# A change to a kernel

A Trainium2 kernel in Tile. Each change is traced through the code before it is run; then its result is given, and at the end why.

## The inputs

From the reference program:

~~~python
D_MODEL = 1024
BATCH = 1
SEQ = 1024
DEPTH = 2
N_MIXERS = 2
N_MLSTM_LAYERS = (DEPTH + N_MIXERS - 1) // N_MIXERS
N_ATTN_LAYERS = DEPTH // N_MIXERS
MLSTM_HEADS = 4
MLSTM_QK_DIM = D_MODEL // (2 * MLSTM_HEADS)
MLSTM_V_DIM = D_MODEL // MLSTM_HEADS
MLSTM_CHUNK = 128
MLSTM_N_GATES = 4 * MLSTM_HEADS
MLSTM_IN_WIDTH = 2 * MLSTM_HEADS * MLSTM_QK_DIM + 2 * D_MODEL + MLSTM_N_GATES
FGATE_BIAS_LO = 3.0
FGATE_BIAS_HI = 6.0
ATTN_HEAD_DIM = 64
ATTN_Q_HEADS = D_MODEL // ATTN_HEAD_DIM
ATTN_KV_HEADS = 4
ATTN_GROUP = ATTN_Q_HEADS // ATTN_KV_HEADS
WINDOW = 128
ATTN_BLOCK = 128
ATTN_IN_WIDTH = (ATTN_Q_HEADS + 2 * ATTN_KV_HEADS) * ATTN_HEAD_DIM
ROPE_THETA = 10000.0
D_FF = -(-(8 * D_MODEL) // (3 * 256)) * 256
EPS = 1e-6
kernel_name = "bidir_mlstm_swa_hybrid_trunk"
_drawn_inputs = setup_inputs
def setup_inputs(seed: int = 0) -> dict:
    key = jax.random.key(seed)
    ks = jax.random.split(key, 16)
    f32 = jnp.float32
    def w(k, shape, fan_in):
        return jax.random.normal(k, shape, f32) * (fan_in ** -0.5)
    x = jax.random.normal(ks[0], (BATCH, SEQ, D_MODEL), f32)
    positions = jnp.broadcast_to(jnp.arange(SEQ, dtype=jnp.int32), (BATCH, SEQ))
    norm_mix_w = 1.0 + 0.02 * jax.random.normal(ks[1], (DEPTH, D_MODEL), f32)
    norm_ffn_w = 1.0 + 0.02 * jax.random.normal(ks[2], (DEPTH, D_MODEL), f32)
    norm_final_w = 1.0 + 0.02 * jax.random.normal(ks[3], (D_MODEL,), f32)
    mlstm_w_in = w(ks[4], (N_MLSTM_LAYERS, D_MODEL, MLSTM_IN_WIDTH), D_MODEL)
    fbias = jnp.linspace(FGATE_BIAS_LO, FGATE_BIAS_HI, MLSTM_HEADS, dtype=f32)
    base = jnp.stack([jnp.zeros_like(fbias), fbias, jnp.zeros_like(fbias), fbias], axis=0)
    mlstm_b_gate = (base[None] + 0.1 * jax.random.normal(ks[5], (N_MLSTM_LAYERS, 4, MLSTM_HEADS), f32)
                    ).reshape(N_MLSTM_LAYERS, MLSTM_N_GATES)
    mlstm_norm_w = 1.0 + 0.02 * jax.random.normal(ks[6], (N_MLSTM_LAYERS, D_MODEL), f32)
    mlstm_w_out = w(ks[7], (N_MLSTM_LAYERS, D_MODEL, D_MODEL), D_MODEL)
    attn_w_in = w(ks[8], (N_ATTN_LAYERS, D_MODEL, ATTN_IN_WIDTH), D_MODEL)
    attn_sink = 0.5 * jax.random.normal(ks[9], (N_ATTN_LAYERS, ATTN_Q_HEADS), f32)
    attn_w_out = w(ks[10], (N_ATTN_LAYERS, ATTN_Q_HEADS * ATTN_HEAD_DIM, D_MODEL), ATTN_Q_HEADS * ATTN_HEAD_DIM)
    ffn_w_in = w(ks[11], (DEPTH, D_MODEL, 2 * D_FF), D_MODEL)
    ffn_w_out = w(ks[12], (DEPTH, D_FF, D_MODEL), D_FF)
    return {"x": x, "positions": positions, "norm_mix_w": norm_mix_w, "norm_ffn_w": norm_ffn_w,
            "norm_final_w": norm_final_w, "mlstm_w_in": mlstm_w_in, "mlstm_b_gate": mlstm_b_gate,
            "mlstm_norm_w": mlstm_norm_w, "mlstm_w_out": mlstm_w_out, "attn_w_in": attn_w_in,
            "attn_sink": attn_sink, "attn_w_out": attn_w_out, "ffn_w_in": ffn_w_in,
            "ffn_w_out": ffn_w_out}
def setup_inputs(seed=0):
    import zlib
    import numpy as np
    out = dict(_drawn_inputs(seed))
    spreads = {}
    factors = {'norm_ffn_w': 2.905,
     'norm_final_w': 8.987,
     'mlstm_norm_w': 4.691,
     'attn_sink': 64.0,
     'attn_w_in': 2.725,
     'attn_w_out': 2.731}
    for name, (base, spread) in spreads.items():
        noise = np.random.default_rng([zlib.crc32(name.encode()), seed]).standard_normal(out[name].shape)
        drawn = base * np.exp(spread * noise) if base else spread * noise
        out[name] = __import__('jax').numpy.asarray(drawn.astype(out[name].dtype))
    for name, factor in factors.items():
        out[name] = (out[name] * factor).astype(out[name].dtype)
    return out
~~~

## The kernel

This version passes the check below. Parts that the changes do not touch are left out, as marked.

~~~python
import math
from contextlib import ExitStack, contextmanager
from fractions import Fraction
import numpy as np
import concourse.bass as bass
import concourse.tile as tile
from concourse import mybir
from concourse._compat import with_exitstack
from concourse.masks import make_identity
F32 = mybir.dt.float32
F32R = mybir.dt.float32r
I32 = mybir.dt.int32
AF = mybir.ActivationFunctionType
ALU = mybir.AluOpType
PSUM = bass.MemoryType.PSUM
DRAM = bass.MemoryType.DRAM
P = 128
S = 1024
D = 1024
KT = D // P
HALF = 512
NH = 4
DV = 256
VX = DV + 2
NC = 8
DFF = 2816
NF = DFF // P
EPS = 1e-6
NEG = -3.0e38
SLAB = 2 * S
N_SLABS = 21
FF_CHUNKS = ((0, 5), (5, 10), (10, 16), (16, 22))
NQ = 19
MAGIC = 12582912.0
TWO_PI = 6.283185307179586
def _pieces(n, bits):
    rest = Fraction("6.28318530717958647692528676655900576839433879875021164194988918461563281257")
    out = []
    for _ in range(n):
        step = Fraction(2) ** (math.floor(math.log2(float(rest))) - bits + 1)
        q = (rest / step).__floor__() * step
        out.append(float(q))
        rest -= q
    return out
def weave(main, fill=()):
    n = 0
    for i, m in enumerate(main):
        m()
        while n < len(fill) * (i + 1) // len(main):
            fill[n]()
            n += 1
def three(pairs):
    return [(l[a], r[b]) for a, b in ((0, 0), (0, 1), (1, 0)) for l, r in pairs]
class Trunk:
    def __init__(self, ctx, tc, h):
        self.tc, self.nc, self.h = tc, tc.nc, h
        self.n = 0
        pool = lambda name, bufs: ctx.enter_context(tc.tile_pool(name=name, bufs=bufs))
# ... lines 59 to 61 left out
        dram = ctx.enter_context(tc.tile_pool(name="keep", bufs=1, space=DRAM))
        self.ykeep = [dram.tile([P, SLAB], F32, name=f"ykeep{i}") for i in range(6)]
        self.gkeep = dram.tile([4, NH, S], F32, name="gkeep")
        self.xkeep = dram.tile([P, KT, S], F32, name="xkeep")
        self.rkeep = dram.tile([4, 64, P], F32, name="rkeep")
        self.bounce = [dram.tile([4, 4, 32, S], F32, name=f"bounce{i}") for i in range(5)]
        self.pending = None
        self.cut_tiles = []
        self.tiles = self.feed(self.sources())
    def nm(self, s):
        self.n += 1
        return f"{s}_{self.n}"
    @contextmanager
    def phase(self, name, n_t2, banks):
        tc = self.tc
        with tc.tile_pool(name=name, bufs=2) as tmp:
            with tc.tile_pool(name=name + "p", bufs=2, space=PSUM) as ps:
                self.tmp, self.n_t2, self.ps, self.banks = tmp, n_t2, ps, banks
                yield
    def slab(self, dtype=F32):
        return self.sl.tile([P, SLAB], dtype, name=self.nm("slab"), tag="slab")
    def t(self, shape, dtype, tag, bufs):
        return self.tmp.tile(shape, dtype, name=self.nm(tag), tag=tag, bufs=bufs)
    def t2(self, dtype=F32):
        return self.t([P, HALF], dtype, "t2", self.n_t2)
    def bank(self, tag):
        return self.ps.tile([P, HALF], F32, name=self.nm(tag), tag=tag, bufs=self.banks[tag])
    def setup(self):
        nc, c = self.nc, self.const
        self.nw = c.tile([P, 6, KT], F32, name="nw")
        nc.scalar.dma_start(self.nw, self.h["norms"])
        self.ident = c.tile([P, P], F32, name="ident")
        make_identity(nc, self.ident)
        self.ones = c.tile([P, P], F32, name="ones")
        nc.vector.memset(self.ones, 1.0)
        self.mhalf = c.tile([P, NC], F32, name="mhalf")
        nc.vector.memset(self.mhalf, -0.5)
    def sources(self):
        h = self.h
        out = [(h["m_gate"], P)]
        out += [(h["m_in"][u], D) for u in range(3 * NH)]
        out += [(h["m_out"][u], D) for u in range(4)]
        ffn = [[], []]
        for i in range(2):
            for f0, f1 in FF_CHUNKS:
                ffn[i] += [(h["ffn_in"][i, f], D) for f in range(f0, f1)]
                ffn[i] += [(h["ffn_out"][i, dp, :, 2 * f0 * P:2 * f1 * P], (f1 - f0) * P) for dp in range(KT // 2)]
        att = [(h["a_in"][u], D) for u in range(6)] + [(h["a_out"][u], D) for u in range(4)]
        return out + ffn[0] + att + ffn[1]
    def feed(self, srcs):
        def load(i):
            raw = self.slab()
            self.nc.sync.dma_start(raw[:, :srcs[i][0].shape[-1]], srcs[i][0])
            return raw
        nxt = load(0)
        for i, (src, cols) in enumerate(srcs):
            raw, n = nxt, src.shape[-1]
            for o in range(0, n, cols):
                if o + cols == n and i + 1 < len(srcs):
                    nxt = load(i + 1)
                yield raw[:, o:o + cols], cols
    def cut(self, dst=None):
        nc = self.nc
        r, n = next(self.tiles)
        if dst is None:
            hi = self.wp.tile([P, D], F32R, name=self.nm("wh"), tag="wh", bufs=2)
            lo = self.wp.tile([P, D], F32R, name=self.nm("wl"), tag="wl", bufs=2)
        else:
            hi, lo = dst[:, :n], dst[:, n:2 * n]
        nc.scalar.activation(hi[:, :n], r, AF.Copy)
        nc.gpsimd.tensor_tensor(lo[:, :n], r, hi[:, :n].bitcast(F32), op=ALU.subtract)
        return hi, lo
    def w(self):
        return self.cut_tiles.pop() if self.cut_tiles else self.cut()
    def ahead(self):
        if not self.cut_tiles:
            self.cut_tiles.append(self.cut())
    def split(self, hi, lo, src, eng=None):
        self.nc.scalar.activation(hi, src, AF.Copy)
        (eng or self.nc.vector).tensor_tensor(lo, src, hi.bitcast(F32), op=ALU.subtract)
    def split_scaled(self, hi, lo, src, scale):
        self.nc.scalar.activation(hi, src, AF.Copy, scale=scale)
        self.nc.vector.scalar_tensor_tensor(
            lo, src, scale, hi.bitcast(F32), op0=ALU.mult, op1=ALU.subtract
        )
    def mm3(self, out, pairs, start=True, stop=True):
        jobs = three(pairs)
        for i, (l, r) in enumerate(jobs):
            self.nc.tensor.matmul(
                out, lhsT=l, rhs=r,
                start=start and i == 0, stop=stop and i == len(jobs) - 1,
            )
    def product(self, pairs, done, n, rows=P, cols=HALF):
        st = {}
        def part(i):
            if i == 0:
                p = pairs()
                st["ps"] = self.bank("mm")[:rows, :cols]
                st["jobs"] = three(p[:-1]) + three(p[-1:])
            jobs = st["jobs"]
            for j in range(len(jobs) * i // n, len(jobs) * (i + 1) // n):
                l, r = jobs[j]
                self.nc.tensor.matmul(st["ps"], lhsT=l, rhs=r, start=j == 0, stop=j == len(jobs) - 1)
            if i == n - 1:
                done(st["ps"])
        return [lambda i=i: part(i) for i in range(n)]
    def load_x(self, src):
        self.x = [self.slab() for _ in range(4)]
        for half in range(2):
            o = slice(half * HALF, (half + 1) * HALF)
            for j in range(4):
                self.nc.sync.dma_start(
                    self.x[j].rearrange("p (k t) -> p k t", k=2)[:, :, o], src[:, 2 * j:2 * j + 2, o]
                )
    def xv(self, d, half):
        o = (d % 2) * S + half * HALF
        return self.x[d // 2][:, o:o + HALF]
    def norm_begin(self, which, final=False):
        self.which = which
        self.seen = [0, 0]
        self.final = final
        self.R = self.const.tile([P, S], F32, name=self.nm("R"), tag="R", bufs=1)
        self.rcol = self.const.tile([P, NC], F32, name=self.nm("rcol"), tag="rcol", bufs=1)
        if not final:
            self.hn = [[self.slab(F32R) for _ in range(4)] for _ in range(2)]
    def hnv(self, k, half):
        o = (k % 2) * S + half * HALF
        return self.hn[0][k // 2][:, o:o + HALF], self.hn[1][k // 2][:, o:o + HALF]
    def norm_split(self, d, half):
        self.split_scaled(*self.hnv(d, half), self.xv(d, half), self.nw[:, self.which, d:d + 1])
    def norm_square(self, d, half, eng=None):
        nc = self.nc
        x, acc = self.xv(d, half), self.Rv(half)
        n = self.seen[half]
        self.seen[half] += 1
        if n == 0:
            nc.scalar.activation(acc, x, AF.Square)
            return
        sq = self.t2()
        nc.scalar.activation(sq, x, AF.Square)
        eng = nc.vector if n == KT - 1 else eng or nc.gpsimd
        eng.tensor_tensor(acc, acc, sq, op=ALU.add)
    def norm_add(self, d, half):
        if not self.final:
            self.norm_split(d, half)
        self.norm_square(d, half)
    def rsqrt(self, out, ss, n, tag, w):
        nc = self.nc
        v = self.t([P, w], F32, tag + "v", 2)
        g = self.t([P, w], F32, tag + "g", 2)
        nc.vector.tensor_scalar(v, ss, 1.0 / n, EPS, op0=ALU.mult, op1=ALU.add)
        nc.gpsimd.tensor_tensor(out, v, self.mhalf[:, :w], op=ALU.pow)
        for _ in range(2):
            nc.vector.scalar_tensor_tensor(g, out, -0.5, out, op0=ALU.mult, op1=ALU.mult)
            nc.vector.tensor_tensor(g, g, v, op=ALU.mult)
            nc.vector.scalar_tensor_tensor(out, g, 1.5, out, op0=ALU.add, op1=ALU.mult)
    def norm_sums(self, half):
        nc = self.nc
        pss = self.bank("mx")
        acc = self.Rv(half)
        for j in range(4):
            nc.tensor.matmul(
                pss[:, j:j + 1], lhsT=acc[:, j * P:(j + 1) * P], rhs=self.ones[:, 0:1], start=True, stop=True
            )
        self.rsqrt(self.rcol[:, half * 4:half * 4 + 4], pss[:, 0:4], D, "n", 4)
    def norm_rows(self, half):
        nc = self.nc
        dg = self.t2()
        for j in range(4):
            c = half * 4 + j
            nc.vector.tensor_scalar(dg[:, j * P:(j + 1) * P], self.ident, self.rcol[:, c:c + 1], None, op0=ALU.mult)
        rb = self.bank("mx")
        nc.tensor.matmul(rb, lhsT=self.ones, rhs=dg, start=True, stop=True)
        nc.scalar.activation(self.Rv(half), rb, AF.Copy)
    def norm_out(self, half):
        nc = self.nc
        for k in range(KT):
            f = self.t2()
            w = self.nw[:, self.which, k:k + 1]
            if k % 3 == 2:
                nc.scalar.activation(f, self.xv(k, half), AF.Copy, scale=w)
                nc.gpsimd.tensor_tensor(f, f, self.Rv(half), op=ALU.mult)
            else:
                nc.vector.scalar_tensor_tensor(
                    f, self.xv(k, half), w, self.Rv(half), op0=ALU.mult, op1=ALU.mult
                )
            nc.sync.dma_start(self.h["out"][:, k, half * HALF:(half + 1) * HALF], f)
    def norm_end(self):
        sums = lambda: [self.norm_sums(half) for half in range(2)]
        rows = lambda: [self.norm_rows(half) for half in range(2)]
        self.pending = [sums, rows]
    def settle(self):
        if self.pending:
            self.pending.pop(0)()
    def Rv(self, half):
        return self.R[:, half * HALF:(half + 1) * HALF]
    def dense_pairs(self, w, half, m=P):
        hi, lo = w
        return [((hi[:, k * m:(k + 1) * m], lo[:, k * m:(k + 1) * m]), self.hnv(k, half)) for k in range(KT)]
    def dense(self, w, half, m=P):
        box = []
        for f in self.product(lambda: self.dense_pairs(w, half, m), box.append, 1, rows=m):
            f()
        return box[0]
    def v_parts(self, box, c, done):
        half, o = c // 4, (c % 4) * P
        def pairs():
            if c == 0:
                box["w"] = [self.w(), self.w()]
            out = []
            for k in range(KT):
                x, w = self.hnv(k, half), box["w"][k // 4]
                e = (k % 4) * DV
                out.append(((x[0][:, o:o + P], x[1][:, o:o + P]), (w[0][:, e:e + DV], w[1][:, e:e + DV])))
            return out
        return self.product(pairs, done, 4, cols=DV)
    def ffn(self, i, which, final=False, between=None, spill=None):
        nc = self.nc
        def gate(f, half, pg, pu, ht):
            s = self.t2()
            nc.vector.tensor_tensor(s, pg, self.Rv(half), op=ALU.mult)
            nc.scalar.activation(s, s, AF.Silu)
            nc.gpsimd.tensor_tensor(s, s, self.Rv(half), op=ALU.mult)
            nc.vector.tensor_tensor(s, s, pu, op=ALU.mult)
            o = half * HALF
            self.split(ht[:, o:o + HALF], ht[:, S + o:S + o + HALF], s)
        for ci, (f0, f1) in enumerate(FF_CHUNKS):
            last = ci == len(FF_CHUNKS) - 1
            nk = f1 - f0
            hs = []
            if ci == 1 and between:
                between()
            for f in range(f0, f1):
                wg, wu = self.w(), self.w()
                ht = self.slab(F32R)
                hs.append(ht)
                for half in range(2):
                    pg = self.dense(wg, half)
                    self.settle()
                    if half == 1:
# ... lines 302 to 347 left out
            if last:
                self.norm_end()
    def out_pair(self, ys, last=False):
        nc = self.nc
        st = {}
        def piece(d, half):
            def pairs():
                if d % 2 == 0 and half == 0:
                    st["w"] = self.w()
                if d % 2 == 1 and half == 0:
                    self.ahead()
                w = st["w"]
                c = (d % 2) * HALF
                return [
                    (
                        (w[0][:, c + (2 * j + k) * P:c + (2 * j + k + 1) * P], w[1][:, c + (2 * j + k) * P:c + (2 * j + k + 1) * P]),
                        (y[half][:, k * HALF:(k + 1) * HALF], y[half][:, S + k * HALF:S + (k + 1) * HALF]),
                    )
                    for j, y in enumerate(ys) for k in range(2)
                ]
            def done(po):
                x = self.xv(d, half)
                nc.vector.tensor_tensor(x, x, po, op=ALU.add)
                if last:
                    self.norm_add(d, half)
            return self.product(pairs, done, 6)
        return sum((piece(d, half) for d in range(KT) for half in range(2)), [])
    def take_back(self, kept, y):
        raw = self.slab()
        self.nc.sync.dma_start(raw, kept)
        def halves():
            for half in range(2):
                t = self.slab(F32R)
                for j in range(2):
                    o = j * HALF
                    self.split(
                        t[:, o:o + HALF], t[:, S + o:S + o + HALF],
                        raw[:, j * S + half * HALF:j * S + (half + 1) * HALF], self.nc.vector if j else self.nc.gpsimd,
                    )
                y.append(t)
        return halves
    def gates(self):
        nc, h, c = self.nc, self.h, self.rows_pool
        V, A, T = nc.vector, nc.scalar, nc.tensor
        w = self.w()
        bg = c.tile([16, 1], F32, name="bg")
        A.dma_start(bg, h["bgate"])
        rows = self.rows_pool.tile([P, SLAB], F32R, name="rows")
        nc.gpsimd.memset(rows.bitcast(F32), 0.0)
        E = self.t2()[:, :P]
        V.memset(E, 0.0)
        for base in (0, -64):
            nc.gpsimd.affine_select(
                out=E, in_=E, pattern=[[-1, P]], compare_op=ALU.not_equal, fill=1.0,
                base=base, channel_multiplier=1,
            )
        self.sel = c.tile([P, P], F32R, name="sel")
        V.tensor_copy(self.sel, E)
        gr = self.slab()
        Q = 64
        ps = [self.dense(w, half, 16) for half in range(2)]
        yield
        for half in range(2):
            d = gr[:16, half * HALF:(half + 1) * HALF]
            V.tensor_tensor(d, ps[half], self.Rv(half)[:16], op=ALU.mult)
            V.tensor_scalar(d, d, bg, None, op0=ALU.add)
        A.dma_start(self.gkeep.rearrange("k h s -> (k h) s"), gr[:16, :S])
        tl = self.slab()
        gi = iter(range(16))
        tile_ = lambda: (lambda o: tl[:Q, o * P:(o + 1) * P])(next(gi))
        I, F, a, e, z, z2, p, b, M, it = (tile_() for _ in range(10))
        for dst, j in ((F, 2), (I, 0)):
            nc.sync.dma_start(dst, self.gkeep[j:j + 2].rearrange("d h (c l) -> (d h c) l", l=P))
        yield
        V.scalar_tensor_tensor(a, F, -1.0, F, op0=ALU.mult, op1=ALU.max)
        A.activation(e, a, AF.Exp, scale=-1.0)
        V.tensor_scalar(a, e, 2.0, None, op0=ALU.add)
        V.reciprocal(z2, a)
        V.tensor_tensor(z, e, z2, op=ALU.mult)
        V.tensor_tensor(z2, z, z, op=ALU.mult)
# ... lines 428 to 430 left out
        V.scalar_tensor_tensor(p, p, 1.0, z, op0=ALU.add, op1=ALU.mult)
        V.tensor_scalar(F, F, 0.0, None, op0=ALU.min)
        V.scalar_tensor_tensor(F, p, -2.0, F, op0=ALU.mult, op1=ALU.add)
        def scan(out, d0, d1, op0, op1):
            V.tensor_tensor_scan(out[0:32], d0[0:32], d1[0:32], NEG if op1 == ALU.max else 0.0, op0=op0, op1=op1)
            V.tensor_tensor_scan(
                out[32:Q][:, ::-1], d0[32:Q][:, ::-1], d1[32:Q][:, ::-1],
                NEG if op1 == ALU.max else 0.0, op0=op0, op1=op1,
            )
# ... lines 440 to 444 left out
        sm = c.tile([Q, 6], F32, name="msmall")
        bl, cl, am, mp, ml, nml = (sm[:, j:j + 1] for j in range(6))
        for src, dst in ((b, bl), (cm, cl)):
            V.tensor_copy(dst[0:32], src[0:32, P - 1:P])
            V.tensor_copy(dst[32:Q], src[32:Q, 0:1])
        V.tensor_tensor(am, bl, cl, op=ALU.add)
# ... lines 451 to 470 left out
        V.tensor_tensor(ml, mp, cl, op=ALU.max)
        V.tensor_scalar(nml, ml, -1.0, None, op0=ALU.mult)
        V.tensor_scalar(M, cm, mp, None, op0=ALU.max)
# ... lines 474 to 488 left out
        V.tensor_tensor(e, b, M, op=ALU.add)
# ... lines 490 to 494 left out
        self.col = c.tile([P, 3, Q], F32, name="col")
# ... lines 496 to 501 left out
        self.sp = c.tile([P, Q], F32, name="sp")
        V.tensor_copy(self.sp, pd[:, :Q])
    def cidx(self, c, d, hh):
        return 32 * d + hh * NC + c
    def m_in(self, hh, t):
        nc, h = self.nc, self.h
        V, A = nc.vector, nc.scalar
        st = {}
        def feature(unit, w, half):
            dst = lambda: t["qk" if unit == 0 else "so"][:, w * S + half * HALF:w * S + (half + 1) * HALF]
            def pairs():
                if w == 0 and half == 0:
                    t["qk" if unit == 0 else "so"] = self.slab()
                if half == 0:
                    st["w"] = self.w()
                else:
                    self.ahead()
                return self.dense_pairs(st["w"], half)
            def done(ps):
                if unit == 0 and w == 0:
                    V.scalar_tensor_tensor(
                        dst(), ps, 128.0 ** -0.5, self.Rv(half), op0=ALU.mult, op1=ALU.mult
                    )
                else:
                    V.tensor_tensor(dst(), ps, self.Rv(half), op=ALU.mult)
                if unit:
                    A.activation(dst(), dst(), AF.Sigmoid)
            return self.product(pairs, done, 8)
        def value(c):
            def done(ps):
                if c == 0:
                    vx = t["vx"] = [
                        self.sl.tile([P, NC, VX], F32R, name=self.nm("vx"), tag="slab") for _ in range(2)
                    ]
                    for i, val in ((0, 1.0), (1, 0.0)):
                        V.memset(vx[i][:, :, DV:DV + 1].bitcast(F32), val)
                        V.memset(vx[i][:, :, DV + 1:VX].bitcast(F32), 0.0)
                vx = t["vx"]
                self.split_scaled(vx[0][:, c, :DV], vx[1][:, c, :DV], ps, self.rcol[:, c:c + 1])
            return self.v_parts(st, c, done)
        fs = sum((feature(u, w, half) for u in range(2) for w in range(2) for half in range(2)), [])
        return fs, sum((value(c) for c in range(NC)), [])
    def m_mix(self, hh, st, keep):
        nc = self.nc
        V, A, G, T = nc.vector, nc.scalar, nc.gpsimd, nc.tensor
        y = []
        def scores(half):
            if half == 0:
                st["s"] = [self.slab(F32R) for _ in range(2)]
            pst = self.bank("mx")
            q, k = st["qk"][:, :S], st["qk"][:, S:]
            for cc in range(4):
                c = half * 4 + cc
                T.matmul(
                    pst[:, cc * P:(cc + 1) * P], lhsT=k[:, c * P:(c + 1) * P],
                    rhs=q[:, c * P:(c + 1) * P], start=True, stop=True,
                )
            for d in range(2):
                r = 32 * d + hh
                pm = self.bank("pk")
                T.matmul(
                    pm, lhsT=self.sel[:, r:r + 1].broadcast_to([P, P]),
                    rhs=self.nM[:, half * HALF:(half + 1) * HALF], start=True, stop=True,
                )
                w = self.t2()
                for cc in range(4):
                    c = half * 4 + cc
# ... lines 569 to 580 left out
                o = d * HALF
                self.split(t[:, o:o + HALF], t[:, S + o:S + o + HALF], w, G)
        def prep(d, j):
            half = j ^ d
# ... lines 585 to 588 left out
            o = d * HALF
            pi = self.bank("pn")
            T.matmul(
                pi, lhsT=self.sel[:, r:r + 1].broadcast_to([P, P]),
                rhs=self.it[:, half * HALF:(half + 1) * HALF], start=True, stop=True,
            )
            f = self.t2()
            V.tensor_tensor(f, q[:, half * HALF:(half + 1) * HALF], pi, op=ALU.mult)
            self.split(st["q"][:, o:o + HALF], st["q"][:, S + o:S + o + HALF], f, V)
            pk = self.bank("pk")
            for cc in range(4):
                c = half * 4 + cc
                T.transpose(pk[:, cc * P:(cc + 1) * P], k[:, c * P:(c + 1) * P], self.ident)
            f = self.t2()
            V.tensor_tensor(
                f.rearrange("p (c e) -> p c e", c=4), pk.rearrange("p (c e) -> p c e", c=4),
                self.col[:, 1, self.cidx(4 * half, d, hh):self.cidx(4 * half, d, hh) + 4].unsqueeze(2).broadcast_to([P, 4, P]), op=ALU.mult,
            )
            self.split(st["k"][:, o:o + HALF], st["k"][:, S + o:S + o + HALF], f, G)
        cp = [None, None]
        prev = [None, None]
        def part(t, d, cc):
            o = d * HALF + cc * P
            return t[:, o:o + P], t[:, S + o:S + o + P]
        def state(s, d):
            c = s if d == 0 else NC - 1 - s
            vx = st["vx"]
            prev[d] = cp[d]
            if s == NC - 1:
                return
            if s == 0 and d == 0:
                st["c"] = [self.t([P, VX], F32, f"cf{i}", 1) for i in range(2)]
            cf = st["c"][d]
            pk = self.bank("pk")
            self.mm3(pk[:, :VX], [(part(st["k"], d, c % 4), (vx[0][:, c], vx[1][:, c]))])
            if s == 0:
                V.tensor_copy(cf, pk[:, :VX])
# ... lines 626 to 629 left out
            cp[d] = (self.t([P, VX], F32R, "cp", 6), self.t([P, VX], F32R, "cp", 6))
            self.split(*cp[d], cf, G)
        def step(s, d):
            if s == 0 and d == 0:
# ... lines 634 to 656 left out
        def scale():
            st["rs"] = self.t([P, NC], F32, "rs", 2)
            self.rsqrt(st["rs"], st["ss"], DV, "m", NC)
        def finish(half, dv):
# ... lines 661 to 673 left out
            V.scalar_tensor_tensor(
                f, pt, self.nw[:, 5, 2 * hh + dv:2 * hh + dv + 1],
                so[:, dv * S + half * HALF:dv * S + (half + 1) * HALF], op0=ALU.mult, op1=ALU.mult,
            )
            if keep is None:
                o = dv * HALF
                self.split(y[half][:, o:o + HALF], y[half][:, S + o:S + o + HALF], f, G)
            else:
                nc.sync.dma_start(keep[:, dv * S + half * HALF:dv * S + (half + 1) * HALF], f)
        early = [lambda: scores(0), lambda: scores(1), lambda: prep(0, 0), lambda: prep(1, 0)]
        steps = []
        for s in range(NC):
            for d in range(2):
                if s == 4:
                    steps.append(lambda d=d: prep(d, 1))
                steps.append(lambda s=s, d=d: state(s, d))
            for d in range(2):
                steps.append(lambda s=s, d=d: step(s, d))
        late = [scale] + [lambda half=half, dv=dv: finish(half, dv) for half in range(2) for dv in range(2)]
        return early, steps, late, y
    def mlstm(self):
        nc, h = self.nc, self.h
        with ExitStack() as es:
            self.rows_pool = es.enter_context(self.tc.tile_pool(name="rows", bufs=1))
            es.enter_context(self.phase("m", 5, dict(mm=2, pn=2, pk=2, mx=2)))
            gates = self.gates()
            self.load_x(h["x"])
            self.norm_begin(0)
            for half in range(2):
                for d in range(KT):
                    self.norm_split(d, half)
                for d in range(KT):
                    self.norm_square(d, half, nc.gpsimd if half else nc.vector)
            next(gates)
            for half in range(2):
                self.norm_sums(half)
                self.norm_rows(half)
            st = [{} for _ in range(NH)]
            ins = [self.m_in(hh, st[hh]) for hh in range(NH)]
            mix = [self.m_mix(hh, st[hh], self.ykeep[hh] if hh < NH - 1 else None) for hh in range(NH)]
            marks = (0, 8, 20, 28, 36)
            for i, f in enumerate(ins[0][0]):
                if i in marks:
                    next(gates, None)
                f()
            weave(mix[0][0], ins[0][1])
            y01, y2 = [[], []], []
            for hh in range(NH):
                early, steps, late, y = mix[hh]
                if hh + 1 < NH:
                    weave(steps, ins[hh + 1][0])
                    nxt = mix[hh + 1][0]
                    both = [late[0], late[1], late[2], nxt[0], late[3], nxt[1], late[4], nxt[2], nxt[3]]
                    weave(both, ins[hh + 1][1])
                else:
                    self.load_x(h["x"])
                    for j in range(2):
                        self.take_back(self.ykeep[j], y01[j])()
                    weave(steps + late, self.out_pair(y01))
                    self.take_back(self.ykeep[2], y2)()
            self.norm_begin(1)
            weave(self.out_pair([y2, y], True))
            self.norm_end()
    def rope_tables(self):
        nc = self.nc
        V, A = nc.vector, nc.scalar
        tab = self.slab()
        self.cos, self.sin = tab[:, :S], tab[:, S:]
        s1, s2 = self.slab(), self.slab()
        ang, kh = s1[:, :S], s1[:, S:]
        r1, kl = s2[:, :S], s2[:, S:]
        invf = self.const.tile([P, 1], F32, name="invf")
# ... lines 746 to 749 left out
        V.tensor_scalar(ang, kl, invf, None, op0=ALU.mult)
# ... lines 751 to 767 left out
        V.tensor_scalar(r1, r, 1.5707963267948966, None, op0=ALU.add)
        V.tensor_scalar(kh, r1, 3.141592653589793, -TWO_PI, op0=ALU.is_gt, op1=ALU.mult)
        V.tensor_tensor(r1, r1, kh, op=ALU.add)
        V.tensor_scalar(r1, r1, lim, -lim, op0=ALU.min, op1=ALU.max)
        A.activation(self.cos, r1, AF.Sin)
    def rope_in(self, u, scale, pre=None):
        nc = self.nc
        V, G = nc.vector, nc.gpsimd
        st = {"late": []}
        def first(half, p1):
            t = st[half] = self.slab()
            a, b, c, d = (t[:, j * HALF:(j + 1) * HALF] for j in range(4))
            o = half * HALF
            V.tensor_tensor(a, p1, self.cos[:, o:o + HALF], op=ALU.mult)
            V.tensor_tensor(d, p1, self.sin[:, o:o + HALF], op=ALU.mult)
        def second(half, p2):
# ... lines 784 to 797 left out
            for q in range(4):
# ... lines 799 to 801 left out
                )
        def dense(w, half):
            def pairs():
                if half == 0:
                    st["w"] = self.w()
                else:
                    self.ahead()
                if pre and w == 0 and half == 1:
                    self.settle()
                if pre and w == 1 and half == 0:
                    self.settle()
                    pre()
                    for i, p in enumerate(st["late"]):
                        first(i, p)
                return self.dense_pairs(st["w"], half)
            def done(ps):
                if w:
                    second(half, ps)
                elif pre:
                    st["late"].append(ps)
                else:
                    first(half, ps)
            return self.product(pairs, done, 12)
        return sum((dense(w, half) for w in range(2) for half in range(2)), [])
    def load_q(self, g):
        self.qst[g] = [self.slab(F32R) for _ in range(2)]
        for i, t in enumerate(self.qst[g]):
            self.nc.sync.dma_start(
                t.bitcast(F32).rearrange("p (h s) -> p h s", h=2),
                self.bounce[1 + g][2 * i:2 * i + 2].rearrange("h q r s -> (q r) h s"),
            )
    def load_k(self, g):
        t = self.ks[g] = self.slab(F32R)
        for i in range(2):
            self.nc.sync.dma_start(
                t[64 * i:64 * i + 64].bitcast(F32).rearrange("p (a s) -> p a s", a=2),
                self.bounce[0][g].rearrange("(a j) r s -> (j r) a s", a=2),
            )
    def attn_values(self):
        st = {}
        def value(c):
            def done(ps):
                if c == 0:
                    self.vt = [
                        self.slab(F32R).rearrange("p (c g a e) -> p c g a e", c=NC, g=2, a=2) for _ in range(2)
                    ]
                for j in range(2):
                    src = ps[:, j * P:(j + 1) * P].rearrange("p (g e) -> p g e", g=2)
                    v = self.vt[j]
                    self.split_scaled(v[:, c, :, 0], v[:, c, :, 1], src, self.rcol[:, c:c + 1])
            return self.v_parts(st, c, done)
        return sum((value(c) for c in range(NC)), [])
    @staticmethod
    def band(b):
        k0, k1 = max(b - 1, 0), min(b + 2, NC)
        return k0, k1 - k0
    def attn_soft(self, g, b, st):
        nc = self.nc
        V, A, G, T = nc.vector, nc.scalar, nc.gpsimd, nc.tensor
        k0, nk = self.band(b)
        n = nk * P
        m0 = (k0 - (b - 1)) * P
        def head(hd):
            if hd == 0:
                st["e"] = self.t([P, 4, 3 * P], F32, "e", 3)
                st["m"] = [self.t([P, 4], F32, "sm" + x, 3) for x in "mde"]
            e, (mx, dn, ek) = st["e"], st["m"]
            qst, kk = self.qst[g], self.ks[g]
            ps = self.bank("sc")
            lq = qst[hd // 2][:, (hd % 2) * S + b * P:(hd % 2) * S + (b + 1) * P]
            for j in range(2):
                T.matmul(
                    ps[:, :n], lhsT=lq, rhs=kk[:, j * S + k0 * P:j * S + (k0 + nk) * P],
                    start=j == 0, stop=j == 1,
                )
            c, s = slice(hd, hd + 1), slice(4 * g + hd, 4 * g + hd + 1)
            V.tensor_tensor_reduce(
                out=e[:, hd, :n], in0=ps[:, :n], in1=self.mask[:, m0:m0 + n], scale=1.0, scalar=self.nsink[:, s],
                op0=ALU.add, op1=ALU.min, accum_out=mx[:, c],
            )
            A.activation(e[:, hd, :n], e[:, hd, :n], AF.Exp, bias=mx[:, c], scale=-1.0, accum_out=dn[:, c])
            A.activation(ek[:, c], mx[:, c], AF.Exp, bias=self.sink[:, s])
        def scale(j):
            e, (mx, dn, ek) = st["e"], st["m"]
            d = dn[:, j:j + 2]
            V.tensor_tensor(d, d, ek[:, j:j + 2], op=ALU.add)
            V.reciprocal(d, d)
            G.tensor_tensor(
                e[:, j:j + 2, :n], e[:, j:j + 2, :n], d.unsqueeze(2).broadcast_to([P, 2, n]), op=ALU.mult,
            )
        return [lambda hd=hd: head(hd) for hd in range(4)], [lambda j=j: scale(j) for j in (0, 2)]
    def attn_tr(self, g, b, st):
        k0, nk = self.band(b)
        def block(t):
            pt = self.bank("tp")
            for i, hd in enumerate((0, 2, 1, 3)):
                self.nc.tensor.transpose(pt[:, i * P:(i + 1) * P], st["e"][:, hd, t * P:(t + 1) * P], self.ident)
            hi, lo = self.t2(F32R), self.t2(F32R)
            self.split(hi, lo, pt)
            st.setdefault("p", []).append((hi, lo))
        return [lambda t=t: block(t) for t in range(nk)]
    def attn_pv(self, g, b, st):
        nc = self.nc
        V, A, G = nc.vector, nc.scalar, nc.gpsimd
        pts = st["p"]
        vt = self.vt[g // 2][:, :, g % 2].rearrange("p c a e -> p c (a e)")
        k0, nk = self.band(b)
        po = self.bank("mx")
        for i in range(2 * nk):
            nc.tensor.matmul(
                po, lhsT=vt[:, k0 + i % nk, :], rhs=pts[i % nk][i // nk], start=i == 0, stop=i == 2 * nk - 1
            )
        t = self.R[:64, :HALF]
        A.activation(t, po[64:128], AF.Copy)
        o = self.R[:, HALF + b % 2 * 256:HALF + b % 2 * 256 + 256]
        for par in range(2):
            V.tensor_tensor(
                o[par * 64:par * 64 + 64], po[0:64, par * 256:par * 256 + 256], t[:, par * 256:par * 256 + 256],
                op=ALU.add,
            )
        o2 = o.rearrange("p (j t) -> p j t", j=2)
        if g < 2:
            keep = self.ykeep[3 + g].rearrange("p (j t) -> p j t", j=2)
            nc.sync.dma_start(keep[:, :, b * P:(b + 1) * P], o2)
        else:
            c = (b % 4) * P
            if c == 0:
                self.y23[g - 2].append(self.slab(F32R))
            yy = self.y23[g - 2][b // 4].rearrange("p (a j t) -> p a j t", a=2, j=2)
            self.split(yy[:, 0, :, c:c + P], yy[:, 1, :, c:c + P], o2, G)
    def attn_setup(self):
        nc = self.nc
        V, G = nc.vector, nc.gpsimd
        mask = self.mask = self.const.tile([P, 3 * P], F32, name="mask")
# ... lines 936 to 944 left out
        self.sink = self.const.tile([P, 16], F32, name="sink")
        nc.sync.dma_start(self.sink, self.h["sink"])
        self.nsink = self.const.tile([P, 16], F32, name="nsink")
        V.tensor_scalar(self.nsink, self.sink, -1.0, None, op0=ALU.mult)
    def attn(self):
        nc = self.nc
        def tables():
            for half in range(2):
                for tab in (self.cos, self.sin):
                    tb = tab[:, half * HALF:(half + 1) * HALF]
                    (nc.gpsimd if half else nc.vector).tensor_tensor(tb, tb, self.Rv(half), op=ALU.mult)
        with self.phase("a", 6, dict(mm=3, sc=2, tp=2, mx=1)):
            self.qst, self.ks, self.y23 = {}, {}, [[], []]
            weave(self.rope_in(1, -0.125, tables))
            weave(self.rope_in(0, None))
            values = self.attn_values()
            values[4:4] = [lambda: self.load_q(0)]
            values[12:12] = [lambda: self.load_k(0)]
            weave(values)
            units = [(g, b) for g in range(4) for b in range(NC)]
            n = len(units)
            st = [{} for _ in units]
            qs = sum((self.rope_in(1 + g, -0.125) for g in range(1, 4)), [])
            y01 = [[], []]
            outs = self.out_pair(y01)
            nq = no = 0
            backs = []
            for i in range(n + 2):
                so, sc = self.attn_soft(*units[i], st[i]) if i < n else ([], [])
                tr = self.attn_tr(*units[i - 1], st[i - 1]) if 1 <= i <= n else []
                pv = [lambda: self.attn_pv(*units[i - 2], st[i - 2])] if i >= 2 else []
                main = [so[:1], so[1:2], pv, tr[:1], so[2:3] + sc[:1], tr[1:2], so[3:], tr[2:], sc[1:]]
                main = [m for m in main if m]
                if i % NC == 6 and i < n - NC:
                    g = i // NC + 1
                    main[-1] += [lambda: self.load_q(g), lambda: self.load_k(g)]
                if i in (NQ - 2, NQ - 1):
                    j = i + 2 - NQ
                    backs.append(self.take_back(self.ykeep[3 + j], y01[j]))
                if i == NQ:
                    for f in backs:
                        f()
                    self.load_x(self.xkeep)
                if i < NQ:
                    k = len(qs) * (i + 1) // NQ
                    fill, nq = qs[nq:k], k
                else:
                    k = len(outs) * (i - NQ) // (n + 1 - NQ)
                    fill, no = outs[no:k], k
                weave([lambda m=m: [f() for f in m] for m in main], fill)
            self.norm_begin(3)
            weave(self.out_pair(self.y23, True))
            self.norm_end()
    def dump(self):
        for j in range(4):
            self.nc.sync.dma_start(
                self.h["out"][:, 2 * j:2 * j + 2, :], self.x[j].rearrange("p (k t) -> p k t", k=2)
            )
    def run(self, stop=None):
        self.setup()
        self.mlstm()
        if stop == 1:
            return self.dump()
        with self.phase("f0", 10, dict(mm=6, mx=2)):
            self.attn_setup()
            self.ffn(0, 2, between=self.rope_tables, spill=self.xkeep)
# ... lines 1011 to 1013 left out
        if stop == 3:
            return self.dump()
        with self.phase("f1", 10, dict(mm=6, mx=2)):
            self.ffn(1, 4, final=True)
@with_exitstack
def trunk(ctx: ExitStack, tc: tile.TileContext, h, stop=None):
    Trunk(ctx, tc, h).run(stop)
def _pack(w):
    k, n = w.shape[0] // P, w.shape[1]
    return w.reshape(k, P, n).transpose(1, 0, 2).reshape(P, k * n)
def _two(a, b):
    return np.concatenate([_pack(a), _pack(b)], axis=1)
def _pack_out(wo):
    w = wo.reshape(2, 4, P, 2, 4, P).transpose(0, 3, 2, 4, 1, 5)
    return np.ascontiguousarray(w).reshape(4, P, 2 * D)
# ... lines 1029 to 1047 left out
    units = []
# ... lines 1049 to 1062 left out
    units = [qs[0], ab(wk), _two(wv[:512], wv[512:])] + qs[1:]
# ... lines 1064 to 1075 left out
def kernel(**inputs):
# ... lines 1077 to 1080 left out
    for name, a in arrange(inputs).items():
        arrays[f"in_{name}_dram"] = a
        h[name] = nc.dram_tensor(
            f"in_{name}_dram", a.shape, mybir.dt.from_np(a.dtype), kind="ExternalInput"
        ).ap()
    h["out"] = nc.dram_tensor("out_0_dram", (P, KT, S), F32, kind="ExternalOutput").ap()
# ... lines 1087 to 1092 left out
~~~

## The check

Each version is built for the chip and then run in the instruction-level simulator with its race detector on. The run must end, and the outputs must be finite and agree with the reference within bounds. A version can fail by a data race, a semaphore race, a deadlock, NaN or inf, wrong values, a read of memory that it has not written, or a refusal by the build. The simulator fills memory that was never written with NaN and refuses most reads of bytes that still belong to an earlier tile. Tile gives a tile its slot at its first write; tiles of one tag take their slots in the order in which the code first writes them, while other ready work may be reordered; a deadlock over slots is found when the kernel is built. The race detector takes semaphore waits and drains, with what follows from them, as order. Queue order serves between TensorE's matmuls and transposes, except in the row-tile case below; on another engine it does not order a compute instruction's write after an earlier compute instruction's read, whatever the distance. It also counts as data races, when nothing orders them, two engines on one PSUM bank and 32-partition quadrant, reads included; two matmuls from different row tiles of one tiling mode into one bank and quadrant; and two Pool instructions in which different Q7 cores both read or both write the same 16 partitions, the cores being counted from each operand's start partition. A wait on an engine's compute instruction covers its earlier compute instructions. Most reads of SBUF or PSUM bytes last written under another tensor's name are refused, padding included.

## Change 1, to the kernel above

~~~diff
--- before.py
+++ after.py
@@ -120,7 +120,7 @@
                 if o + cols == n and i + 1 < len(srcs):
                     nxt = load(i + 1)
                 yield raw[:, o:o + cols], cols
-    def cut(self, dst=None):
+    def cut(self, dst=None, fast=False):
         nc = self.nc
         r, n = next(self.tiles)
         if dst is None:
@@ -128,11 +128,14 @@
             lo = self.wp.tile([P, D], F32R, name=self.nm("wl"), tag="wl", bufs=2)
         else:
             hi, lo = dst[:, :n], dst[:, n:2 * n]
-        nc.scalar.activation(hi[:, :n], r, AF.Copy)
-        nc.gpsimd.tensor_tensor(lo[:, :n], r, hi[:, :n].bitcast(F32), op=ALU.subtract)
+        m = n // 2 if fast else n
+        for o in range(0, n, m):
+            c = slice(o, o + m)
+            nc.scalar.activation(hi[:, c], r[:, c], AF.Copy)
+            (nc.vector if fast else nc.gpsimd).tensor_tensor(lo[:, c], r[:, c], hi[:, c].bitcast(F32), op=ALU.subtract)
         return hi, lo
-    def w(self):
-        return self.cut_tiles.pop() if self.cut_tiles else self.cut()
+    def w(self, fast=False):
+        return self.cut_tiles.pop() if self.cut_tiles else self.cut(fast=fast)
     def ahead(self):
         if not self.cut_tiles:
             self.cut_tiles.append(self.cut())
@@ -189,16 +192,18 @@
         return self.hn[0][k // 2][:, o:o + HALF], self.hn[1][k // 2][:, o:o + HALF]
     def norm_split(self, d, half):
         self.split_scaled(*self.hnv(d, half), self.xv(d, half), self.nw[:, self.which, d:d + 1])
-    def norm_square(self, d, half, eng=None):
+    def norm_square(self, d, half, eng=None, sqr=None):
         nc = self.nc
         x, acc = self.xv(d, half), self.Rv(half)
         n = self.seen[half]
         self.seen[half] += 1
+        sq = self.t2() if n else acc
+        if sqr:
+            sqr.tensor_tensor(sq, x, x, op=ALU.mult)
+        else:
+            nc.scalar.activation(sq, x, AF.Square)
         if n == 0:
-            nc.scalar.activation(acc, x, AF.Square)
             return
-        sq = self.t2()
-        nc.scalar.activation(sq, x, AF.Square)
         eng = nc.vector if n == KT - 1 else eng or nc.gpsimd
         eng.tensor_tensor(acc, acc, sq, op=ALU.add)
     def norm_add(self, d, half):
@@ -263,18 +268,29 @@
         for f in self.product(lambda: self.dense_pairs(w, half, m), box.append, 1, rows=m):
             f()
         return box[0]
-    def v_parts(self, box, c, done):
-        half, o = c // 4, (c % 4) * P
-        def pairs():
-            if c == 0:
-                box["w"] = [self.w(), self.w()]
-            out = []
-            for k in range(KT):
-                x, w = self.hnv(k, half), box["w"][k // 4]
-                e = (k % 4) * DV
-                out.append(((x[0][:, o:o + P], x[1][:, o:o + P]), (w[0][:, e:e + DV], w[1][:, e:e + DV])))
-            return out
-        return self.product(pairs, done, 4, cols=DV)
+    def v_parts(self, done):
+        st = {}
+        def part(c, j, n, i):
+            if (c, j, i) == (0, 0, 0):
+                st["w"] = [self.w(True), self.w(True)]
+            half, o = c // 4, (c % 4) * P
+            if j == 0 and i == 0:
+                st[c] = self.bank("mm")[:, :DV]
+            w = st["w"][j]
+            pairs = []
+            for k in range(4):
+                x, e = self.hnv(4 * j + k, half), k * DV
+                pairs.append(((x[0][:, o:o + P], x[1][:, o:o + P]), (w[0][:, e:e + DV], w[1][:, e:e + DV])))
+            jobs = three(pairs)
+            for a in range(len(jobs) * i // n, len(jobs) * (i + 1) // n):
+                l, r = jobs[a]
+                self.nc.tensor.matmul(
+                    st[c], lhsT=l, rhs=r, start=j == 0 and a == 0, stop=j == 1 and a == len(jobs) - 1
+                )
+            if j == 1 and i == n - 1:
+                done(c, st[c])
+        order = [(0, 0), (1, 0), (0, 1), (1, 1)] + [(c, j) for c in range(2, NC) for j in range(2)]
+        return [lambda c=c, j=j, i=i: part(c, j, 2, i) for c, j in order for i in range(2)]
     def ffn(self, i, which, final=False, between=None, spill=None):
         nc = self.nc
         def gate(f, half, pg, pu, ht):
@@ -405,8 +421,11 @@
         V.tensor_copy(self.sel, E)
         gr = self.slab()
         Q = 64
-        ps = [self.dense(w, half, 16) for half in range(2)]
         yield
+        ps = []
+        for half in range(2):
+            ps.append(self.dense(w, half, 16))
+            yield
         for half in range(2):
             d = gr[:16, half * HALF:(half + 1) * HALF]
             V.tensor_tensor(d, ps[half], self.Rv(half)[:16], op=ALU.mult)
@@ -527,8 +546,8 @@
                 if unit:
                     A.activation(dst(), dst(), AF.Sigmoid)
             return self.product(pairs, done, 8)
-        def value(c):
-            def done(ps):
+        def value(c, ps):
+            if True:
                 if c == 0:
                     vx = t["vx"] = [
                         self.sl.tile([P, NC, VX], F32R, name=self.nm("vx"), tag="slab") for _ in range(2)
@@ -538,9 +557,8 @@
                         V.memset(vx[i][:, :, DV + 1:VX].bitcast(F32), 0.0)
                 vx = t["vx"]
                 self.split_scaled(vx[0][:, c, :DV], vx[1][:, c, :DV], ps, self.rcol[:, c:c + 1])
-            return self.v_parts(st, c, done)
         fs = sum((feature(u, w, half) for u in range(2) for w in range(2) for half in range(2)), [])
-        return fs, sum((value(c) for c in range(NC)), [])
+        return fs, self.v_parts(value)
     def m_mix(self, hh, st, keep):
         nc = self.nc
         V, A, G, T = nc.vector, nc.scalar, nc.gpsimd, nc.tensor
@@ -604,7 +622,7 @@
                 f.rearrange("p (c e) -> p c e", c=4), pk.rearrange("p (c e) -> p c e", c=4),
                 self.col[:, 1, self.cidx(4 * half, d, hh):self.cidx(4 * half, d, hh) + 4].unsqueeze(2).broadcast_to([P, 4, P]), op=ALU.mult,
             )
-            self.split(st["k"][:, o:o + HALF], st["k"][:, S + o:S + o + HALF], f, G)
+            self.split(st["k"][:, o:o + HALF], st["k"][:, S + o:S + o + HALF], f, V)
         cp = [None, None]
         prev = [None, None]
         def part(t, d, cc):
@@ -696,15 +714,16 @@
         with ExitStack() as es:
             self.rows_pool = es.enter_context(self.tc.tile_pool(name="rows", bufs=1))
             es.enter_context(self.phase("m", 5, dict(mm=2, pn=2, pk=2, mx=2)))
+            self.norm_begin(0)
             gates = self.gates()
             self.load_x(h["x"])
-            self.norm_begin(0)
+            next(gates)
             for half in range(2):
                 for d in range(KT):
                     self.norm_split(d, half)
+                next(gates)
                 for d in range(KT):
-                    self.norm_square(d, half, nc.gpsimd if half else nc.vector)
-            next(gates)
+                    self.norm_square(d, half, nc.vector, None if half else nc.gpsimd)
             for half in range(2):
                 self.norm_sums(half)
                 self.norm_rows(half)
@@ -726,11 +745,11 @@
                     both = [late[0], late[1], late[2], nxt[0], late[3], nxt[1], late[4], nxt[2], nxt[3]]
                     weave(both, ins[hh + 1][1])
                 else:
+                    for f in [self.take_back(self.ykeep[j], y01[j]) for j in range(2)]:
+                        f()
                     self.load_x(h["x"])
-                    for j in range(2):
-                        self.take_back(self.ykeep[j], y01[j])()
-                    weave(steps + late, self.out_pair(y01))
-                    self.take_back(self.ykeep[2], y2)()
+                    back = lambda: self.take_back(self.ykeep[2], y2)()
+                    weave(steps + [back] + late + [lambda: None] * 4, self.out_pair(y01))
             self.norm_begin(1)
             weave(self.out_pair([y2, y], True))
             self.norm_end()
@@ -838,9 +857,8 @@
                 self.bounce[0][g].rearrange("(a j) r s -> (j r) a s", a=2),
             )
     def attn_values(self):
-        st = {}
-        def value(c):
-            def done(ps):
+        def value(c, ps):
+            if True:
                 if c == 0:
                     self.vt = [
                         self.slab(F32R).rearrange("p (c g a e) -> p c g a e", c=NC, g=2, a=2) for _ in range(2)
@@ -849,8 +867,7 @@
                     src = ps[:, j * P:(j + 1) * P].rearrange("p (g e) -> p g e", g=2)
                     v = self.vt[j]
                     self.split_scaled(v[:, c, :, 0], v[:, c, :, 1], src, self.rcol[:, c:c + 1])
-            return self.v_parts(st, c, done)
-        return sum((value(c) for c in range(NC)), [])
+        return self.v_parts(value)
     @staticmethod
     def band(b):
         k0, k1 = max(b - 1, 0), min(b + 2, NC)
@@ -969,17 +986,17 @@
             outs = self.out_pair(y01)
             nq = no = 0
             backs = []
-            for i in range(n + 2):
+            for i in range(n + 3):
                 so, sc = self.attn_soft(*units[i], st[i]) if i < n else ([], [])
-                tr = self.attn_tr(*units[i - 1], st[i - 1]) if 1 <= i <= n else []
-                pv = [lambda: self.attn_pv(*units[i - 2], st[i - 2])] if i >= 2 else []
-                main = [so[:1], so[1:2], pv, tr[:1], so[2:3] + sc[:1], tr[1:2], so[3:], tr[2:], sc[1:]]
+                tr = self.attn_tr(*units[i - 2], st[i - 2]) if 2 <= i <= n + 1 else []
+                pv = [lambda: self.attn_pv(*units[i - 3], st[i - 3])] if i >= 3 else []
+                main = [so[:1], pv, so[1:2], tr[:1], so[2:3] + sc[:1], tr[1:2], so[3:], tr[2:], sc[1:]]
                 main = [m for m in main if m]
                 if i % NC == 6 and i < n - NC:
                     g = i // NC + 1
                     main[-1] += [lambda: self.load_q(g), lambda: self.load_k(g)]
-                if i in (NQ - 2, NQ - 1):
-                    j = i + 2 - NQ
+                if i in (NQ - 1, NQ):
+                    j = i + 1 - NQ
                     backs.append(self.take_back(self.ykeep[3 + j], y01[j]))
                 if i == NQ:
                     for f in backs:
@@ -989,7 +1006,7 @@
                     k = len(qs) * (i + 1) // NQ
                     fill, nq = qs[nq:k], k
                 else:
-                    k = len(outs) * (i - NQ) // (n + 1 - NQ)
+                    k = len(outs) * (i - NQ) // (n + 2 - NQ)
                     fill, no = outs[no:k], k
                 weave([lambda m=m: [f() for f in m] for m in main], fill)
             self.norm_begin(3)
~~~

### Trace

1. Hunks in order.
- `cut`/`w`: `fast` splits the hi/lo cut into two column halves and puts the subtract on VectorE; tags `wh`, `wl` (bufs=2).
- `norm_square`: optional `sqr` engine squares by `tensor_tensor`; tag `t2`, tile `R`.
- `v_parts`: one list for all chunks; order (0,0),(1,0),(0,1),(1,1), then c=2..7; tag `mm`.
- `gates`: one yield before the dense products, one after each.
- `m_in.value`, `attn_values`: callback `(c, ps)`.
- `prep`: k split on VectorE.
- `mlstm`: `norm_begin(0)` first; three `next(gates)`; GpSimd squares for half 0; `take_back` 0,1 before `load_x`; `take_back` 2 inside the weave.
- `attn`: `tr` lags 2, `pv` lags 3, n+3 trips; `take_back` at i=18,19; tags `e`, `t2`, `mx`, `ykeep[3]`, `ykeep[4]`.

2. `cut(fast)`. n=1024, m=512, o=0,512: both halves of `hi`, `lo` are written. VectorE writing an F32R tile with subtract is the form `split` uses with `self.nc.vector`; both inputs start at partition 0. `fast` is reached only from `v_parts`. Covered.

3. `norm_square`. n=0: `sq = acc`, GpSimd writes `Rv(0)` = x*x; SBUF operands only, all 128 partitions from partition 0, so each Q7 core keeps its own 16. Adds go to VectorE. Half 1: `sqr` None, ScalarE Square. `norm_add` passes no `sqr` and behaves as before. Same sums.

4. `v_parts`. 16 (c,j) pairs × 2 = 32 parts, equal to the old 8×4, so `values[4:4]`, `values[12:12]` still fit. `jobs` has 12 entries; i=0 runs a=0..5, i=1 runs a=6..11. `start` only at j=0,a=0, `stop` at j=1,a=11. `hnv(4*j+k)` with `w[j]` and e=k·256 equals the old `k//4`, `k%4`. Can two open groups clear each other's bits? `st[0]` and `st[1]` are separate [128,512] fp32 tiles, 2 KiB each, a whole bank; the Trainium skill, "PSUM — Partial Sum Buffer", says the first matmul clears only the bank that holds its output. Slots: phase m has mm=2; `st[0]`, `st[1]` take both, (0,1) finishes `st[0]` and `done` reads it before `st[2]` starts. The previous `mm` tiles belong to finished feature products. Phase a has mm=3 and the `st["late"]` tiles were read in `rope_in(1)`. No slot cycle. Weight order: two `w(True)` at the first part, as before; both `wh` slots are free because the previous feature's matmuls precede.

5. `gates`. Printed yields: old 2 plus hidden ones, with 1 `next` before the marks; new 4 with 3 `next` before the marks. At the marks the generator resumes at the `Rv` multiply in both versions, after `norm_rows`. `next` 2 follows `norm_split` of half 0 and runs `dense(w,0,16)`, reading `hnv(k,0)`, all eight written; `next` 3 likewise for half 1. `self.hn` exists since `norm_begin(0)` is earlier. `ps[0]`, `ps[1]` hold both `mm` banks until mark 0, where i=0 calls `next` before `f()`. `E` (tag t2) is released after the copy into `sel`. First writes to `slab` tag: two raws precede x now; the live count at start is about 4+8+2+2, below N_SLABS=21 (pool creation lines are left out).

6. `mlstm` last head. `ykeep[0]`, `[1]`, `[2]` are written in `late` of heads 0–2, all before hh=3. `out_pair(y01)` has 16×6=96 parts; main is 34 steps+1+5+4=44. Fill reads `y01` at first call, already filled, and `self.x` after `load_x`. Slab pressure: head 3 holds qk, so, vx×2, s×2, q, k, h =9; y01 4; x 4; feed raws 2; total 19. At `back`: raw+2=22, but q, k, s, vx, qk have their last readers in `steps`, written earlier. `finish` adds 2 for `y`. x frees at fill end only much later, yet five or more slabs free after `steps`. `hn` was last read by head 3's values. Parts of `step`, `prep`, `finish` are left out. On printed lines no cycle forms. `out_pair([y2, y])` runs after `y2` is filled.

7. `attn`, tag `e` bufs=3. `e(i)` first written at `so[0]` of trip i; last read by `tr` in trip i+2. At trip i, `e(i-2)`, `e(i-1)`, `e(i)` are live: 3 slots; `e(i-3)` was released in trip i-1. Fits exactly. `sm*` bufs=3 end in trip i.

8. Tag `t2`, n_t2=6. `tr(u)` takes 2·nk ≤ 6 tiles in trip u+2; `pv(u)` reads them in trip u+3, in main position 2, before `tr[:1]` of that trip. The old code had the same lag of one trip between `tr` and `pv`, with `pv` in position 3; now fewer fill items fall before `pv`. Does fill take t2 before `pv`? `out_pair.done` with last False takes none; `first` uses a slab; `second` is partly left out. On printed lines the six are read before a seventh is asked for.

9. `ykeep` timing. `pv` at trip i handles unit i-3. g=0 (units 0–7) writes `ykeep[3]` in trips 3–10; g=1 (units 8–15) writes `ykeep[4]` in trips 11–18, the last columns 896:1024 in trip 18's weave. `take_back` j=0 at i=18 reads `ykeep[3]`; j=1 at i=19 reads `ykeep[4]`, before trip 19's weave and after trip 18's. Fully written. At i=19 the append precedes `for f in backs`. Closed by `i in (NQ - 1, NQ)`.

10. Slabs at i=19. `qs` ends in trip 18 (k=len·19/19), so `hn` (8) and `tab` have no later printed reader. Live: vt 2, qst[2] 2, ks[2] 1, raws 2, y01 4, x 4, feed 2 =17; then y23[0][0] at trip 19 (unit 16, c=0). At i=18: hn 8, tab 1, vt 2, qst 2, ks 1, rope slabs ≤2, feed 2, raw 1 =19. Later: y23 2, qst[3]+ks[3] at i=22 overlapping qst[2]: 2+3+3+4+4+2+2=20. Under 21; `pv` lagging more delays y23 allocation, lowering the peak.

11. Lambdas and bounds. `pv` and `load_q` closures run inside the same trip's weave. i runs 0..34: `tr` up to i=33 gives unit 31; `pv` at i=34 gives unit 31. `outs`: k=96·(i−19)/15, 0 at i=19, 96 at i=34; all run. Trip 34 has main=[pv], one entry, fill outs[89:96]. `load_q(g)` at i=6,14,22 reads `bounce[1+g]`; `qs` pacing is unchanged (144 parts; at i=6 k=53 ≥48; i=14 k=113 ≥96). main length at i=6 is 9; the 48th part falls among earlier fill: trip 6 fills 45..52, part 47 runs after main item 4, before `main[-1]`. `R` scratch in `pv`: first use now trip 3, after `tables` read `Rv`; last `pv` precedes `norm_begin(3)`. `y23` is complete before `out_pair(self.y23)`.

12. Weighing. No printed access is unordered, uninitialised or illegal; Tile generates the waits. The tightest spots are slot counts with no margin: `e` at 3 of 3 and `t2` at 6 of 6, closed by `pv` standing before `tr[:1]` in `main`; and the slab tag near 21. The riskiest read is `ykeep[4]` at i=19, closed by `pv` of unit 15 in trip 18. A slot deadlock from hidden `t2` or slab use is the remaining risk. The forecast is a pass.

Verdict before the run: it passes the check (chance of passing: 77 in 100).

### Result

The version passed the check.

## Why change 1 passed

A near version produced NaN or inf:

~~~text
NonfiniteError: ykeep4_70 has 32768 nan elements, 12.5%
~~~

From that version to this one (the hunks that bear on the fault; 12 others are left out):

~~~diff
--- before.py
+++ after.py
@@ -979,6 +996,6 @@
                     g = i // NC + 1
                     main[-1] += [lambda: self.load_q(g), lambda: self.load_k(g)]
-                if i in (NQ - 2, NQ - 1):
-                    j = i + 2 - NQ
+                if i in (NQ - 1, NQ):
+                    j = i + 1 - NQ
                     backs.append(self.take_back(self.ykeep[3 + j], y01[j]))
                 if i == NQ:
~~~

The weak place is the round trip through `ykeep[4]`. With `attn_pv(*units[i - 3], st[i - 3])`, unit 15 (g=1, b=7) is stored by `nc.sync.dma_start(keep[:, :, b * P:(b + 1) * P], o2)` in trip 18. `take_back` issues `dma_start(raw, kept)` at once, ahead of its trip's `weave`. The rule comes from the code's trace order: a read waits only on writes traced before it, and the simulator fills unwritten memory with NaN. So `ykeep[4]` can be read in trip 19 at the earliest. `if i in (NQ - 1, NQ):` with `j = i + 1 - NQ` does that, and the append precedes `for f in backs`.

The near version had the same lag of 3 but kept `(NQ - 2, NQ - 1)`, reading `ykeep[4]` in trip 18, before block 7 was stored. That block is 128 × 2 × 128 = 32768 of 128 × 2048 = 262144 elements, 12.5%, as in `ykeep4_70 has 32768 nan elements, 12.5%`. The message names the tensor only; that `dma_start` is the only printed reader of `ykeep[4]`. The original kernel has the same condition, protected by `units[i - 2]`, which stored unit 15 in trip 17. On a chip the early read would likely fetch stale DRAM (not run).

The trace in hindsight. The forecast was right. Step 9 decided it: unit 15 stored in trip 18, read in trip 19. Step 4, "both `wh` slots are free", is false: one holds the tile cut by `ahead()` in the preceding product's second half, which the first `w(True)` pops; one slot is taken anew. Step 5, "two raws precede x now", is false: `load_x` runs before the first `next(gates)`, so the four x slabs are written first. Step 6, "x frees at fill end", is false: `out_pair([y2, y], True)` still reads and writes the same x slabs after that fill. Steps 5, 6, 8 and 10 rested on left-out lines (pool creation, `prep`, `step`, `finish`, `second`). The result settles the slot doubts over `e`, `t2` and `slab`: the build found no deadlock. The chip was not run.

To carry over. When the lag of a stage in an unrolled software pipeline grows, recompute the trip in which its last store to a spill buffer is traced, and check that each reload of that buffer is traced after it, minding whether the reload stands before or inside the trip's body.
